# Decoder block: differential attention, state-space branch and routed mixture of experts

A Trainium2 kernel in Tile, and a series of changes to it. Each change is traced through the code, then its result is given.

The kernel projects the normalised input on the Tensor engine, computes attention and a state-space branch with a gated output, and routes the tokens to 32 experts. The experts are ranked by load, except expert 0, which takes the last rank: blocks of 128 tokens for heavy ranks use operands split into a rounded part and a remainder, and blocks of 64 tokens for light ranks put gate and up values on partitions 0 to 63 and 64 to 127 of one PSUM tile. Expert weights stream through seven SBUF slots, loaded on the `SP` queue, while PSUM holds six `pg` accumulators and two `pm` scratch tiles. Finished blocks are scattered into `acc` by one-hot matmuls, and `For_i` handles tokens beyond the fixed capacities. Tracked tile dependencies insert the semaphore waits, and `Stream` adds scheduling edges that keep the weight chunks in order.

## The inputs

The reference program's inputs, by name, type and shape:

~~~text
x: float32 [1, 512, 1024]
c: float32 [1, 1024]
w_ada: float32 [1, 1024, 6144]
b_ada: float32 [1, 6144]
norm1_g: float32 [1, 1024]
w_in: float32 [1, 1024, 2048]
lq1: float32 [1, 64]
lk1: float32 [1, 64]
lq2: float32 [1, 64]
lk2: float32 [1, 64]
subln_g: float32 [1, 128]
ssm_a_re: float32 [1, 32, 64]
ssm_a_im: float32 [1, 32, 64]
ssm_log_dt: float32 [1, 32]
ssm_b_re: float32 [1, 32, 64, 16]
ssm_b_im: float32 [1, 32, 64, 16]
ssm_c_re: float32 [1, 32, 16, 64]
ssm_c_im: float32 [1, 32, 16, 64]
ssm_d: float32 [1, 512]
w_glu: float32 [1, 512, 512]
b_glu: float32 [1, 512]
w_out: float32 [1, 1024, 1024]
norm2_g: float32 [1, 1024]
w_router: float32 [1, 1024, 32]
b_router: float32 [1, 32]
w1: float32 [1, 32, 1024, 2048]
b1: float32 [1, 32, 2048]
w2: float32 [1, 32, 1024, 1024]
b2: float32 [1, 32, 1024]
final_g: float32 [1024]
~~~

## The kernel

This version passes the check below. Parts that the changes do not touch are left out, as marked.

~~~python
import math
from contextlib import ExitStack
import concourse.bass as bass
import concourse.tile as tile
from concourse import mybir
from concourse._compat import with_exitstack
F32 = mybir.dt.float32
F32R = mybir.dt.float32r
BF16 = mybir.dt.bfloat16
I32 = mybir.dt.int32
U32 = mybir.dt.uint32
AF = mybir.ActivationFunctionType
OP = mybir.AluOpType
AX = mybir.AxisListType
DRAM = bass.MemoryType.DRAM
PSUM = bass.MemoryType.PSUM
P = 128
D = 1024
KT = 8
S = 512
NT = 4
H = 4
G = 32
GP = 16
CW = 16
T = 8
J = 64
NE = 32
EPS = 1e-6
SWIGLU_LIMIT = 7.0
NHEAVY = 13
NRAW = 7
AHEAD = 3
LAMBDA_INIT = 0.8 - 0.6 * math.exp(-0.3 * 0)
RND = 12582912.0
TWO_PI = 2.0 * math.pi
PI_A = 6.28125
PI_B = float.fromhex('0x1.fb5p-10')
PI_C = TWO_PI - PI_A - PI_B
@with_exitstack
def decoder_block_kernel(ctx: ExitStack, tc: tile.TileContext, A, out):
    nc = tc.nc
    V, ACT, PE, POOL, SP = nc.vector, nc.scalar, nc.tensor, nc.gpsimd, nc.sync
    cst = ctx.enter_context(tc.tile_pool(name="cst", bufs=1))
    ring = ctx.enter_context(tc.tile_pool(name="ring", bufs=1, reuse_waits="tile"))
    drm = ctx.enter_context(tc.tile_pool(name="drm", bufs=1, space=DRAM))
    def raw_tile():
        return ring.tile([P, 2048], F32, name="raw", tag="raw", bufs=4)
    ident = cst.tile([P, P], F32, name="ident")
    ones = cst.tile([P, P], F32, name="ones")
    V.memset(ones, 1.0)
    h2_d = drm.tile([S, D], F32, name="h2_d")
    x1_d = drm.tile([S, D], F32, name="x1_d")
    mod_d = drm.tile([4, D], F32, name="mod_d")
    pre_ctx = ExitStack()
    pre = pre_ctx.enter_context(tc.tile_pool(name="pre", bufs=1))
    att_ctx = ExitStack()
    att = att_ctx.enter_context(tc.tile_pool(name="att", bufs=1, side="right"))
    pp_ctx = ExitStack()
    pp = pp_ctx.enter_context(tc.tile_pool(name="pp", bufs=1, space=PSUM))
    turn_hl = dict(A=-1, B=0)
    def split_tile(t, dt=F32R):
        return ring.tile([P, 2048], dt, name="h" + t, tag="h" + t, bufs=dict(A=3, B=3)[t])
    def hl_tile(t, dt=F32R):
        turn_hl[t] = (turn_hl[t] + 1) % 4
        n = dict(A=3, B=3)[t]
        if turn_hl[t] < n:
            return split_tile(t, dt)
        return pre.tile([P, 2048], dt, name="hl" + t, tag="hl" + t, bufs=4 - n)
    def ps_mm():
        return pp.tile([P, 512], F32, name="mm", tag="mm", bufs=2)
    def ps_tp():
        return pp.tile([P, 512], F32, name="tp", tag="tp", bufs=2)
    def ps_sa():
        return pp.tile([P, 512], F32, name="sa", tag="sa", bufs=3)
    def ps_gv():
        return pp.tile([P, 512], F32, name="gv", tag="gv", bufs=1)
    def t2():
        return att.tile([P, 512], F32, name="t2", tag="T2", bufs=4)
    def t4(*shape):
        return pre.tile([P] + list(shape or (D,)), F32, name="t4", tag="T4", bufs=3)
    def tt(o, a, b, op):
        V.tensor_tensor(o, a, b, op=op)
    def small(name):
        return att.tile([P, GP], F32, name=name)
    def cmul(orr, oi, ar, ai, br, bi, t1):
        tt(t1, ai, bi, OP.mult)
        tt(orr, ar, br, OP.mult)
        tt(orr, orr, t1, OP.subtract)
        tt(t1, ai, br, OP.mult)
        tt(oi, ar, bi, OP.mult)
        tt(oi, oi, t1, OP.add)
    jp = att.tile([P, P], I32, name="jp", tag="T2", bufs=4)
    POOL.iota(jp, pattern=[[1, P]], base=0, channel_multiplier=-1)
    qT = att.tile([P, H, S], F32, name="qT")
    kTt = att.tile([P, H, S], F32, name="kTt")
    vt = att.tile([P, NT, 512], F32, name="vt")
    V.tensor_scalar(ident, jp, 0.0, None, op0=OP.is_equal)
    identb = att.tile([P, P], BF16, name="identb")
    V.tensor_copy(identb, ident)
    maskb = att.tile([P, P], BF16, name="maskb")
    V.tensor_scalar(maskb, jp, 0.0, -1e30, op0=OP.is_gt, op1=OP.mult)
    vec = pre.tile([32, P], F32, name="vec", tag="ga", bufs=1)
    ACT.dma_start(vec[0:8], A['c'].rearrange("o (k p) -> (o k) p", p=P))
    xts = []
    for t2_ in range(2):
        xt = pre.tile([P, 2, D], F32, name="xt", tag="xt", bufs=2)
# ... lines 108 to 111 left out
    vec2 = att.tile([41, P], F32, name="vec2", tag="T2", bufs=4)
    ldt = pre.tile([GP, 2], F32, name="ldt")
# ... lines 114 to 118 left out
    vg = att.tile([4, P], F32, name="vg", tag="T2", bufs=4)
# ... lines 120 to 122 left out
    bt = att.tile([P, 2, GP, CW], F32, name="bt", tag="T2", bufs=4)
    ctt = att.tile([P, 2, GP, CW], F32, name="ctt")
# ... lines 125 to 128 left out
    col = pre.tile([P, 32], F32, name="col")
    V.tensor_copy(col, pv[:, 0:32])
    c_col, n1_col, bsh, bsc = col[:, 0:8], col[:, 8:16], col[:, 16:24], col[:, 24:32]
    cs = pre.tile([P, KT], F32, name="cs")
# ... lines 133 to 135 left out
    csz = att.tile([P, KT, 32], F32, name="csz")
# ... lines 137 to 142 left out
    col2 = pre.tile([P, 41], F32, name="col2")
    V.tensor_copy(col2, pv2[:, 0:41])
    are, aim, bglu_col, sub_col, dsk = col2[:, 0:16], col2[:, 16:32], col2[:, 32:36], col2[:, 36:37], col2[:, 37:41]
    hbg = pre.tile([P, 4], F32, name="hbg")
    V.tensor_scalar(hbg, bglu_col, 0.5, None, op0=OP.mult)
    sub08 = pre.tile([P, 1], F32, name="sub08")
    V.tensor_scalar(sub08, sub_col, 1.0 - LAMBDA_INIT, None, op0=OP.mult)
    mhalf = pre.tile([P, 4], F32, name="mhalf")
    V.memset(mhalf, -0.5)
    edt = pre.tile([GP, 2], F32, name="edt")
    ACT.activation(edt, ldt, AF.Exp)
    dtb = pre.tile([GP, 2, 64], F32, name="dtb", tag="ga", bufs=1)
# ... lines 155 to 159 left out
    ss = pre.tile([P, NT], F32, name="ss")
    rstd = pre.tile([P, NT], F32, name="rstd")
# ... lines 162 to 168 left out
    w_in = A['w_in'][0].rearrange("(k p) n -> p k n", p=P)
    def proj_weights(c0, permute=False):
        w = raw_tile()
        wv = w.rearrange("p (k n) -> p k n", n=256)
# ... lines 173 to 183 left out
    u_d = drm.tile([4, T, P, J], F32, name="u_d")
# ... lines 185 to 194 left out
    hh = pre.tile([P, KT, S], F32R, name="hh", tag="hh")
    hl = pre.tile([P, KT, S], F32R, name="hl", tag="hlo")
    ab = pre.tile([P, 2, KT], F32, name="ab")
    psu = [ps_gv()] + [ps_sa() for _ in range(3)]
    def modulation(kp):
# ... lines 200 to 210 left out
        ga = pre.tile([P, 2, 256], F32, name="ga", tag="T4", bufs=3)
# ... lines 212 to 229 left out
    def features(k):
        for f in range(4):
            fs_ = slice((f % 2) * P, (f % 2 + 1) * P)
            a, b = uw[f // 2][0][:, k, fs_], uw[f // 2][1][:, k, fs_]
            PE.matmul(psu[f], a, hh[:, k], start=(k == 0), stop=False)
            PE.matmul(psu[f], a, hl[:, k], start=False, stop=False)
            PE.matmul(psu[f], b, hh[:, k], start=False, stop=(k == KT - 1))
# ... lines 237 to 252 left out
    pw = pre.tile([P, 2, T, GP], F32, name="pw", tag="pw", bufs=1)
    tmp = pre.tile([P, 4, GP], F32, name="tmp", tag="tmp", bufs=1)
# ... lines 255 to 258 left out
    def cpow(o, n, a, b):
        bc = (lambda z: pw[:, z, b:b + 1].to_broadcast([P, n, GP]))
        cmul(pw[:, 0, o:o + n], pw[:, 1, o:o + n], pw[:, 0, a:a + n], pw[:, 1, a:a + n],
             bc(0), bc(1), tmp[:, 0:n])
# ... lines 263 to 269 left out
    un = pre.tile([P, 2, 2, GP], F32, name="un", tag="un", bufs=1)
# ... lines 271 to 289 left out
    bb = att.tile([P, 2, GP, CW], F32, name="bb")
    t16 = t2()[:, 0:256].rearrange("p (g c) -> p g c", c=CW)
    def bro(x):
        return x[:, :, None].to_broadcast([P, GP, CW])
    cmul(bb[:, 0], bb[:, 1], bt[:, 0], bt[:, 1], bro(fr), bro(fi), t16)
    bb1 = att.tile([P, 2, GP, CW], F32, name="bb1", tag="T2", bufs=4)
# ... lines 296 to 298 left out
    for kp in range(4):
# ... lines 300 to 304 left out
        features(2 * kp + 1)
    def outer(dst, x, part, sign, q4, pw):
        gs = slice(4 * q4, 4 * q4 + 4)
        d4 = dst.rearrange("p (g t c) -> p g t c", t=T, c=CW)
# ... lines 309 to 334 left out
    pwr = pre.tile([P, 2, T, GP], F32, name="pwr", tag="ga", bufs=1)
    for i in range(T):
        V.tensor_copy(pwr[:, :, i], pw[:, :, T - 1 - i])
    FT = [hl_tile("B", F32) for _ in range(2)]
# ... lines 339 to 350 left out
    ut = pre.tile([P, G, J], F32, name="ut", tag="xt", bufs=2)
# ... lines 352 to 354 left out
    def U(g):
        return ut[:, g]
    for i, n in enumerate(('ssm_c_re', 'ssm_c_im')):
        ct = pre.tile([P, 4, 2, 64], F32, name="ct", tag="T4", bufs=3)
# ... lines 359 to 370 left out
    lq = att.tile([1, 4, 64], F32, name="lq", tag="T2", bufs=4)
    for i, n in enumerate(('lq1', 'lk1', 'lq2', 'lk2')):
        POOL.dma_start(lq[:, i], A[n])
    lp = att.tile([1, 2, 64], F32, name="lp", tag="T2", bufs=4)
    V.tensor_tensor(lp, lq[:, 0::2], lq[:, 1::2], op=OP.mult)
    ls = pre.tile([1, 2], F32, name="ls")
# ... lines 377 to 383 left out
    nlam = pre.tile([P, 1], F32, name="nlam")
    V.tensor_copy(nlam, pl[:, 0:1])
    sx = hl_tile("B", F32).rearrange("p (z g j) -> p z g j", z=2, j=J)
    st = pre.tile([P, 2, GP, J], F32, name="st", tag="T8", bufs=1)
# ... lines 388 to 415 left out
    def mod_rows(b2):
# ... lines 417 to 430 left out
        mrow = att.tile([P, 512], F32, name="mrow", tag="T2", bufs=4)
# ... lines 432 to 435 left out
    def ev_q(half):
        return lambda f, ps: ACT.activation(qT[:, 2 * half + f], ps, AF.Copy, scale=0.125)
    def ev_k(half):
        return lambda f, ps: ACT.activation(kTt[:, 2 * half + f], ps, AF.Copy)
# ... lines 440 to 450 left out
    def some_rows(n):
        for _ in range(n):
            if later_rows and next(later_rows[0], 0) == 0:
                later_rows.pop(0)
    wr = pre.tile([P, KT, NE], F32, name="wr", tag="pw", bufs=1)
    ACT.dma_start(wr, A['w_router'][0].rearrange("(k p) n -> p k n", p=P))
    br = pre.tile([1, NE], F32, name="br")
    ACT.dma_start(br, A['b_router'])
    mask = cst.tile([P, NT, NE], BF16, name="mask")
    Gt = cst.tile([P, NT, NE], F32, name="Gt")
    wo = A['w_out'][0].rearrange("(k p) n -> p k n", p=P)
    WOH, WOL = [], []
# ... lines 463 to 477 left out
    def attend(i, h, pr, sm2):
        nk = (i + 1) * P
        qs = slice(i * P, (i + 1) * P)
        mx = pre.tile([P, 4], F32, name="mx", tag="mx", bufs=3)
# ... lines 482 to 502 left out
    def attend_pair(i, half, prs, sm4):
        nk = (i + 1) * P
        qs = slice(i * P, (i + 1) * P)
        mx = pre.tile([P, 4], F32, name="mx", tag="mx", bufs=3)
        ra = pre.tile([P, 4], F32, name="ra", tag="mx", bufs=3)
# ... lines 508 to 532 left out
    def attend_tile(i, half):
        sm4 = pre.tile([P, 2, 2], F32, name="sm4", tag="sm4", bufs=3)
        hs = slice(2 * half, 2 * half + 2)
        pav = ps_gv()[:, 0:256]
        pr2 = hl_tile("A", F32) if i < 2 else pre.tile([P, 2048], F32, name="pr", tag="xt", bufs=2)
# ... lines 538 to 546 left out
        so = pre.tile([P, 2], F32, name="so", tag="so", bufs=2)
        ro = pre.tile([P, 2], F32, name="ro", tag="ro", bufs=2)
# ... lines 549 to 567 left out
    def split_first():
        for h in range(2):
            ACT.activation(mh[:, h], qT[:, h], AF.Copy)
            V.tensor_tensor(ml[:, h], qT[:, h], mh[:, h].bitcast(F32), op=OP.subtract)
    def out_tile(t):
        ts = slice(t * P, (t + 1) * P)
        xh_ = pre.tile([P, 2 * D], F32, name="xh", tag="xt", bufs=2)
# ... lines 575 to 587 left out
        s2 = pre.tile([P, 2], F32, name="s2", tag="s2", bufs=2)
# ... lines 589 to 595 left out
        r2 = pre.tile([P, 2], F32, name="r2", tag="r2", bufs=2)
# ... lines 597 to 604 left out
    def route(t, xh_, r2):
# ... lines 606 to 614 left out
        lg = pre.tile([P, 5, NE], F32, name="lg", tag="ga", bufs=1)
        m8 = pre.tile([P, 16], F32, name="m8", tag="m8", bufs=2)
# ... lines 617 to 631 left out
    imp_d = drm.tile([P, 512], F32, name="imp_d")
    M = []
    def impulse_first():
# ... lines 635 to 639 left out
        bbp = pre.tile([P, 2, GP, 32], F32, name="bbp", tag="T4", bufs=3)
# ... lines 641 to 643 left out
        dd = pre.tile([P, 5, CW], F32, name="dd", tag="ga", bufs=1)
# ... lines 645 to 649 left out
    def impulse(bbp, dd):
# ... lines 651 to 657 left out
        p4 = ps.rearrange("p (q n) -> p q n", q=4)
        V.tensor_tensor(p4[:, :, 0:CW], p4[:, :, 0:CW], dd, op=OP.add)
        im = t4(512)
        ACT.activation(im.rearrange("p (n q) -> p q n", q=4), p4, AF.Copy)
        SP.dma_start(imp_d, im)
        for h in range(2):
# ... lines 664 to 667 left out
    y_d = drm.tile([4, T, P, J], F32, name="y_d")
    def y_block(q4):
        ys = t4(512).rearrange("p (i a j) -> p i a j", a=2, j=J)
        for a in range(2):
            ps = ps_mm()
            sl = slice(64 * a, 64 * (a + 1))
            for i in range(4):
                gp = 4 * q4 + i
                g = 2 * gp + a
                for h in range(2):
                    o = ps[64 * h:64 * h + 64, i * J:(i + 1) * J]
                    PE.matmul(o, M[i // 2].rearrange("p (b n q) -> p b n q", b=4, q=4)
                              [:, 2 * (i % 2) + a, 64 * h:64 * h + 64, q4], U(g), start=True, stop=False)
                for z in range(2):
                    for h in range(2):
                        o = ps[64 * h:64 * h + 64, i * J:(i + 1) * J]
                        c0 = gp * P + 64 * h
                        PE.matmul(o, EE[z][sl, c0:c0 + 64], st[sl, z, gp], start=False, stop=(z == 1))
            ACT.activation(ys[:, :, a], ps[:, 0:256].rearrange("p (i j) -> p i j", j=J), AF.Copy)
        SP.dma_start(y_d[q4].rearrange("t (c g) j -> (t c) (g j)", g=8), ys.rearrange("p i a j -> p (i a j)"))
    def glu(f):
        ps = ps_mm()
        for k in range(4):
            PE.matmul(ps, wg[:, k, f * P:(f + 1) * P], zt[:, k], start=(k == 0), stop=(k == 3))
        sg = t4(512)
        ACT.activation(sg, ps, AF.Tanh, bias=hbg[:, f:f + 1], scale=0.5)
        V.tensor_scalar(sg, sg, 0.5, 0.5, op0=OP.mult, op1=OP.add)
        V.tensor_tensor(sg, sg, zt[:, f], op=OP.mult)
        sv = sg.rearrange("p (t j) -> p t j", t=T)
        ov = mh[:, 4 + f].rearrange("p (j t) -> p t j", t=T)
        ACT.activation(ov, sv, AF.Copy)
        V.tensor_tensor(ml[:, 4 + f].rearrange("p (j t) -> p t j", t=T), sv, ov.bitcast(F32),
                        op=OP.subtract)
    first_impulse = impulse_first()
    mh = pre.tile([P, KT, S], F32R, name="mh", tag="hh")
    ml = pre.tile([P, KT, S], F32R, name="ml", tag="hlo")
    proj_T(wq0, ev_q(0))
    proj_T(proj_weights(768), ev_k(1))
    EE = [hl_tile("B", F32) for _ in range(2)]
# ... lines 707 to 731 left out
    zt = pre.tile([P, 4, 512], F32, name="zt", tag="T8", bufs=1)
# ... lines 733 to 747 left out
    more = ctx.enter_context(tc.tile_pool(name="more", bufs=1, side="right"))
# ... lines 749 to 753 left out
    def weight_tile():
        if turn[0] < 0:
            return loop_weights()
        turn[0] += 1
        if (turn[0] - 1) % NRAW >= NRAW - 4:
            return raw_tile()
        return more.tile([P, 2048], F32, name="raw2", tag="raw2", bufs=NRAW - 4)
    def load(eidx, c):
        w = weight_tile()
        SP.dma_start(w, w1r[eidx, c] if c < 8 else w2r[eidx, c - 8])
        return w
    early = {c: load(0, c) for c in range(7)}
    wi = more.tile([P, 256], I32, name="wi", tag="gg", bufs=1)
    POOL.iota(wi, pattern=[[1, 256]], base=0, channel_multiplier=-1)
    tri = more.tile([P, 256], BF16, name="tri")
    V.tensor_scalar(tri, wi, 0.0, None, op0=OP.is_ge)
    iot = more.tile([P, 512], F32, name="iot")
    POOL.iota(iot, pattern=[[1, 512]], base=0, channel_multiplier=0, allow_small_or_imprecise_dtypes=True)
    io1 = iot[:, None, 1:P + 1]
    io2, io128 = (iot[:, None, i:i + 64].to_broadcast([P, 2, 64]) for i in (1, 129))
    pcol = more.tile([P, NT], F32, name="pcol")
    POOL.iota(pcol, pattern=[[P, NT]], base=0, channel_multiplier=1, allow_small_or_imprecise_dtypes=True)
    ecol = more.tile([P, 2], F32, name="ecol")
    for i in range(4):
        V.tensor_scalar(ecol[32 * i:32 * i + 32, 0:1], pcol[32 * i:32 * i + 32, 0:1], -32.0 * i, None, op0=OP.add)
    b1r = more.tile([P, D], F32, name="b1r", tag="gg", bufs=1)
    for u in range(2):
# ... lines 781 to 783 left out
    b1t = more.tile([P, D], F32R, name="b1t")
    ACT.activation(b1t, b1r, AF.Copy)
    for u in range(2):
        o = 64 * u + 32
        V.tensor_tensor(b1t[o:o + 32], b1r[o:o + 32], b1t[o:o + 32].bitcast(F32), op=OP.subtract)
    rt = pre.tile([24, P], F32, name="rt", tag="ga", bufs=1)
    for i, v in enumerate((mod_d[2:3], A['norm2_g'], mod_d[1:2])):
# ... lines 791 to 793 left out
    rtc = pre.tile([P, 3, KT], F32, name="rtc", tag="un", bufs=1)
# ... lines 795 to 800 left out
    br2 = pre.tile([P, NE], F32, name="br2", tag="tmp", bufs=1)
    V.tensor_copy(br2, pbr[:, 0:NE])
    V.tensor_tensor(wr, wr, rtc[:, 0, :, None].to_broadcast([P, KT, NE]), op=OP.mult)
    g1b = pre.tile([P, D], F32, name="g1b", tag="T4", bufs=3)
    SP.dma_start(g1b, mod_d[0:1].to_broadcast([P, D]))
    rows = pre.tile([P, 2, D], F32, name="rows", tag="T8", bufs=1)
# ... lines 807 to 812 left out
    halves = {}
    def split(w):
        if id(w) in halves:
            return halves.pop(id(w))
        wh, wl = split_tile("A"), split_tile("B")
        ACT.activation(wh, w, AF.Copy)
        V.tensor_tensor(wl, w, wh.bitcast(F32), op=OP.subtract)
        return wh, wl
# ... lines 821 to 827 left out
    mp = ctx.enter_context(tc.tile_pool(name="mp", bufs=1, space=PSUM, reuse_waits="tile"))
    def ps_g():
        if turn[0] < 0:
            return ps_m()
        return mp.tile([P, 512], F32, name="pg", tag="pg", bufs=6)
    def ps_m():
        return mp.tile([P, 512], F32, name="pm", tag="pm", bufs=2)
    tb0 = more.tile([P, NT, 4], F32R, name="tb0")
    V.tensor_copy(tb0[:, :, 2:4], pcol[:, :, None].to_broadcast([P, NT, 2]))
    mo = None
    def slots_of(oh, light, posc, pat, tab, width, pool):
# ... lines 839 to 844 left out
        ms = pool.tile([P, 66], F32, name="ms", tag="ms", bufs=2 if pool is mo else 1)
        V.tensor_copy(ms[:, 0:width], pm[:, 0:width])
        tid = pool.tile([P, 1], U32, name="tid", tag="tid", bufs=2 if pool is mo else 1)
# ... lines 848 to 850 left out
    first_t = more.tile([P, D], F32R, name="first_t", tag="gg", bufs=1)
    oh0 = first_t[:, 0:512].rearrange("p (t q) -> p t q", t=NT)
    pos_t = first_t[:, 512:640].rearrange("p (t e) -> p t e", t=NT)
    first_ms = more.tile([P, 4], F32, name="first_ms")
    first_id = more.tile([P, 1], U32, name="first_id")
# ... lines 856 to 866 left out
    ACT.activation(tb0[:, :, 0:1], Gt[:, :, 0:1], AF.Copy)
    V.tensor_tensor(tb0[:, :, 1:2], Gt[:, :, 0:1], tb0[:, :, 0:1].bitcast(F32), op=OP.subtract)
    for t in range(NT):
        PE.matmul(pmg[:, 0:2], oh0[:, t], tb0[:, t, 0:2], start=(t == 0), stop=(t == NT - 1))
    V.tensor_copy(first_ms[:, 0:2], pmg[:, 0:2])
    def first_gate(ms, g):
        V.tensor_tensor(g, ms[:, 0:1], ms[:, 1:2], op=OP.add)
    pre_ctx.close()
    mo = ctx.enter_context(tc.tile_pool(name="mo", bufs=1, reuse_waits="tile"))
    acc = mo.tile([P, NT, D], F32, name="acc")
# ... lines 877 to 879 left out
    def prepare(r, light, posc, ghi, selc, pat, tab, width, found=None):
        B = Block()
        B.rank, B.light = r, light
        z = "l" if light else "h"
        B.meta = meta = mo.tile([P, 4], F32, name="meta", tag="meta" + z, bufs=3)
        if found is None:
            found = slots_of(mo.tile([P, NT, P], F32R, name="oh", tag="oh", bufs=1), light, posc, pat, tab, width, mo)
        ms, tid = found
        n = 64 if light else P
        B.units = {}
        xg = mo.tile([P, D], F32, name="xg", tag="xg", bufs=2)
        POOL.indirect_dma_start(out=xg[0:n], out_offset=None, in_=h2_d[:, :],
                                in_offset=bass.IndirectOffsetOnAxis(ap=tid[0:n, :1], axis=0))
        B.gate = meta[:, 0:1]
        ghi(ms, B.gate)
        V.tensor_copy(meta[:, 1:2], ms[:, width - 2:width - 1])
        B.xg, B.n, B.selc = xg, n, selc
        return B
    def rows_of(B):
        z, n = ("l", 2) if B.light else ("h", 1)
        B.oT = mo.tile([P, 512], F32R, name="oT", tag="oT" + z, bufs=n)
        V.tensor_scalar(B.oT, iot, B.meta[:, 1:2], None, op0=OP.is_equal)
    def prepare2(B):
        light, xg, n, selc = B.light, B.xg, B.n, B.selc
        if light:
            xT = mo.tile([P, KT, 64], F32, name="xTl", tag="xTl", bufs=2)
            B.aT = mo.tile([P, KT, 64], F32, name="aTl", tag="aTl", bufs=2)
            pt = ps_m()
            for k in range(KT):
                PE.transpose(pt[:, k * 64:(k + 1) * 64], xg[0:64, k * P:(k + 1) * P], ident[0:64, 0:64])
            ACT.activation(xT, pt.rearrange("p (k q) -> p k q", q=64), AF.Copy)
        else:
            B.sel = mo.tile([P, P], F32R, name="sel", tag="sel", bufs=2)
            V.tensor_scalar(B.sel, ones, selc, None, op0=OP.mult)
            xT = mo.tile([P, 2, KT, P], F32R, name="xT", tag="xT", bufs=1)
            B.aT = mo.tile([P, 2, KT, P], F32R, name="aT", tag="aT", bufs=1)
            for hf in range(2):
                pt = ps_m()
                for k in range(4):
                    kk_ = 4 * hf + k
                    PE.transpose(pt[:, k * P:(k + 1) * P], xg[:, kk_ * P:(kk_ + 1) * P], ident)
                pv4 = pt.rearrange("p (k q) -> p k q", q=P)
                ks = slice(4 * hf, 4 * hf + 4)
                ACT.activation(xT[:, 0, ks], pv4, AF.Copy)
                V.tensor_tensor(xT[:, 1, ks], pv4, xT[:, 0, ks].bitcast(F32), op=OP.subtract)
        B.xT = xT
        return B
    class Stream:
        last = None
        def __init__(self):
            self.first = True
        def matmul(self, *args, **kw):
            ins = PE.matmul(*args, **kw)
            if Stream.last is not None and self.first:
                tc.add_manual_dep(ins.ins, Stream.last.ins.name,
                                  mybir.DependencyInfo(mybir.DependencyClass.NoSync, mybir.DependencyReason.DATA),
                                  reason="the order of the chunks")
            self.first = False
            Stream.last = ins
            return ins
    def up_heavy(B, k, wh, wl, pss):
        ST = Stream()
        if k == 0:
            for u in range(2):
                us = slice(64 * u, 64 * u + 64)
                for half in range(2):
                    PE.matmul(pss[2 * u + half], B.sel[us], b1t[us, half * 512:(half + 1) * 512],
                              start=True, stop=False)
        for n in range(4):
            ns = slice(n * 512, (n + 1) * 512)
            ST.matmul(pss[n], B.xT[:, 0, k], wh[:, ns], start=False, stop=False)
            ST.matmul(pss[n], B.xT[:, 0, k], wl[:, ns], start=False, stop=False)
        for n in range(4):
            ST.matmul(pss[n], B.xT[:, 1, k], wh[:, n * 512:(n + 1) * 512], start=False, stop=(k == KT - 1))
    def up_light(B, k, w, pss):
        ST = Stream()
        for half in range(2):
            for u in range(2):
                o = u * D + half * 512
                ST.matmul(pss[half][64 * u:64 * u + 64], B.xT[:, k], w[:, o:o + 512],
                          start=(k == 0), stop=(k == KT - 1))
    def down_heavy(B, j, wh, wl, pss):
        ST = Stream()
        for i in range(2):
            k = 2 * j + i
            for n in range(2):
                ns = slice(i * D + n * 512, i * D + (n + 1) * 512)
                ST.matmul(pss[n], B.aT[:, 0, k], wh[:, ns], start=(k == 0), stop=False)
                ST.matmul(pss[n], B.aT[:, 0, k], wl[:, ns], start=False, stop=False)
            for n in range(2):
                ns = slice(i * D + n * 512, i * D + (n + 1) * 512)
                ST.matmul(pss[n], B.aT[:, 1, k], wh[:, ns], start=False, stop=(k == KT - 1))
    def down_light(B, j, w, pss):
        ST = Stream()
        for i in range(2):
            k = 2 * j + i
            for n in range(2):
                B.last = ST.matmul(pss[0][64 * n:64 * n + 64], B.aT[:, k], w[:, i * D + n * 512:i * D + (n + 1) * 512],
                                   start=(k == 0), stop=(k == KT - 1))
    def am_tile(name):
        return mo.tile([P, 512], F32, name=name, tag="am", bufs=4)
    def unit(gate_p, up_p, gm, um, res):
        V.tensor_scalar(gm, gate_p, SWIGLU_LIMIT, None, op0=OP.min)
        V.tensor_scalar(um, up_p, SWIGLU_LIMIT, -SWIGLU_LIMIT, op0=OP.min, op1=OP.max)
        ACT.activation(gm, gm, AF.Gelu_apprx_sigmoid)
        V.scalar_tensor_tensor(res, um, 1.0, gm, op0=OP.add, op1=OP.mult)
    def by_partition(t, k):
        return t.rearrange("s (j p i) -> s j i p", j=2, i=2)[:, k // 2, k % 2]
    def act_heavy(B, half, gate_p, up_p):
        gm, um = am_tile("gm"), am_tile("um")
        unit(gate_p, up_p, gm, um, um)
        B.units[half] = um
    def turn_heavy(B, half):
        pt = ps_m()
        for k in range(4):
            PE.transpose(pt[:, k * P:(k + 1) * P], by_partition(B.units[half], k), ident)
        u4 = pt.rearrange("p (k q) -> p k q", q=P)
        fs = slice(4 * half, 4 * half + 4)
        hi, lo = B.aT[:, 0, fs, :], B.aT[:, 1, fs, :]
        ACT.activation(hi, u4, AF.Copy)
        V.tensor_tensor(lo, u4, hi.bitcast(F32), op=OP.subtract)
    def leave_light(B, pss):
        for half in range(2):
            B.units[half] = gu = am_tile("gu")
            ACT.activation(gu, pss[half], AF.Copy)
    def act_light(B, half):
        pt = ps_m()
        for k in range(4):
            PE.transpose(pt[:, k * P:(k + 1) * P], by_partition(B.units[half], k), ident)
        p4 = pt.rearrange("p (k u q) -> p u k q", u=2, q=64)
        gb = am_tile("gb").rearrange("p (u k q) -> p u k q", u=2, q=64)
        V.tensor_tensor(gb, p4, bT[:, :, half, :, B.rank:B.rank + 1].to_broadcast([P, 2, 4, 64]), op=OP.add)
        unit(gb[:, 0], gb[:, 1], gb[:, 0], gb[:, 1], B.aT[:, 4 * half:4 * half + 4])
    mask4 = mo.tile([P, NT, 4, NE], BF16, name="mask4", tag="am", bufs=4)
    for t in range(NT):
        ACT.activation(mask4[:, t], mask[:, t, None].to_broadcast([P, 4, NE]), AF.Copy)
    pt_ = ps_m()
    for t in range(NT):
        PE.matmul(pt_[:, 0:2], mask4[:, t].rearrange("p a e -> p (a e)"), tri[:, 128:130],
                  start=(t == 0), stop=(t == NT - 1))
    first = prepare(31, True, None, first_gate, None, io2, tb0, 4, (first_ms, first_id))
    for t in range(1, NT):
        tc.keep_in_program_order(POOL.dma_start(acc[:, t], x1_d[t * P:(t + 1) * P]))
    g2l = mo.tile([P, 512], F32, name="g2l")
    for n in range(2):
        tc.keep_in_program_order(POOL.dma_start(g2l[64 * n:64 * n + 64],
                                                mod_d[3:4, n * 512:(n + 1) * 512].to_broadcast([64, 512])))
    V.tensor_copy(ecol[:, 1:2], pt_[:, 0:1])
    key = mo.tile([P, 4], F32, name="key")
    V.tensor_scalar(key[:, 0:1], ecol[:, 1:2], 32.0, 32.0, op0=OP.mult, op1=OP.add)
    V.tensor_tensor(key[:, 0:1], key[:, 0:1], ecol[:, 0:1], op=OP.subtract)
    V.tensor_scalar(key[:, 1:2], ecol[:, 0:1], 0.0, None, op0=OP.is_gt)
    V.tensor_tensor(key[:, 0:1], key[:, 0:1], key[:, 1:2], op=OP.mult)
    pk = ps_m()
    PE.transpose(pk[:, 0:P], key[:, 0:1].to_broadcast([P, P]), ident)
    gtm = mo.tile([P, NE], F32, name="gtm")
    V.tensor_scalar(gtm, pk[:, 0:NE], key[:, 0:1], 0.0, op0=OP.is_gt, op1=OP.add,
                    accum_out=key[:, 2:3])
    perm2 = mo.tile([P, 2, NE], F32, name="perm2")
    V.memset(perm2[0:64], 0.0)
    perm = mo.tile([P, NE], F32, name="perm")
    V.tensor_scalar(perm, iot[:, 0:NE], key[:, 2:3], None, op0=OP.is_equal)
    permr = mo.tile([P, NE], F32R, name="permr")
    V.tensor_copy(permr, perm)
    bT = mo.tile([P, 2, 2, 4, NE], F32, name="bT")
    for u in range(2):
        pb_ = ps_m()
        bu = b1t[64 * u:64 * u + 64].rearrange("e (h j p i) -> e h j i p", h=2, j=2, i=2)
        for h in range(2):
            for k in range(4):
                o = (4 * h + k) * NE
                PE.matmul(pb_[:, o:o + NE], bu[:, h, k // 2, k % 2], permr[64 * u:64 * u + 64], start=True, stop=True)
        ACT.activation(bT[:, u].rearrange("p h k r -> p (h k r)"), pb_[:, 0:256], AF.Copy)
    po = ps_m()
    for i in range(2):
        PE.matmul(po[0:1, i * NE:(i + 1) * NE], ecol[0:32, i:i + 1], perm[0:32], start=True, stop=True)
    orow = mo.tile([1, 2, NE], F32, name="orow")
    V.tensor_copy(orow, po[0:1, 0:64])
    ordi = mo.tile([1, NE], I32, name="ordi")
    V.tensor_copy(ordi, orow[:, 0])
    for i in range(2):
        V.tensor_copy(perm2[32 * i:32 * i + 32, i], perm[32 * i:32 * i + 32])
    prepare2(first)
    pg2 = mo.tile([P, NT, 2, NE], F32, name="pg2", tag="am", bufs=4)
    V.tensor_copy(pg2[:, :, 0], pos_t.bitcast(F32))
# ... lines 1065 to 1068 left out
    pgT = mo.tile([64, 512], F32, name="pgT", tag="am", bufs=4)
# ... lines 1070 to 1075 left out
    posr = mo.tile([P, NT, NE], F32, name="posr")
    V.tensor_copy(posr, prv[:, 0])
    tb = mo.tile([P, NT, 66], F32R, name="tb")
# ... lines 1079 to 1081 left out
    g2b = more.tile([P, D], F32, name="g2b", tag="gg", bufs=1)
    tc.keep_in_program_order(POOL.dma_start(g2b, mod_d[3:4].to_broadcast([P, D])))
    def gates_by_expert():
        GT = mo.tile([32, 512], F32, name="GT", tag="am", bufs=4)
        pgt = ps_m()
        for t in range(NT):
            PE.transpose(pgt[0:32, t * P:(t + 1) * P], Gt[:, t], ident)
        V.tensor_copy(GT, pgt[0:32])
        return GT
    pend = []
    def down_bias(n):
        ns = slice(n * 512, (n + 1) * 512)
        b2r = mo.tile([32, 512], F32, name="b2r", tag="am", bufs=4)
        SP.dma_start(b2r, A['b2'][0, :, ns])
        V.tensor_tensor(b2r, b2r, g2b[0:32, ns], op=OP.mult)
        GT = gates_by_expert()
# ... lines 1098 to 1101 left out
    def gated(B, pss):
        rows_of(B)
        def rows(ps, g, hi, lo):
            gy = am_tile("gy")
            V.scalar_tensor_tensor(gy, ps, B.gate, g, op0=OP.mult, op1=OP.mult)
            ACT.activation(hi, gy, AF.Copy)
            V.tensor_tensor(lo, gy, hi.bitcast(F32), op=OP.subtract)
        if B.light:
            yy = mo.tile([P, 2, 512], F32R, name="yyl", tag="yyl", bufs=2)
# ... lines 1111 to 1117 left out
        else:
            yy = mo.tile([P, 2, D], F32R, name="yy", tag="yy", bufs=1)
# ... lines 1120 to 1123 left out
    alone = [0]
    def scatter(t, last):
        ps = [ps_g(), ps_g()] if alone[0] and t % 2 else [ps_m(), ps_m()]
        ts = slice(t * P, (t + 1) * P)
        mms = [(n, B.oT[:, ts], yy[:, z, n * 512:(n + 1) * 512])
               for B, yy in pend if not B.light for n in range(2) for z in range(2)]
        mms += [(n, B.oT[:, ts], yy[:, n]) for B, yy in pend if B.light for n in range(2)]
        seen = [0, 0]
        for n, oT, rows in mms:
            seen[n] += 1
            PE.matmul(ps[n], oT, rows, start=(seen[n] == 1), stop=(2 * seen[n] == len(mms)))
        for n in range(2):
            ns = slice(n * 512, (n + 1) * 512)
            V.tensor_tensor(acc[:, t, ns], acc[:, t, ns], ps[n], op=OP.add)
        if last:
            pend.clear()
    def beyond_block(eidx, B):
        turn[0] -= 1 << 20
        def loaded(c):
            w = split_tile("A", F32)
            half, kp2 = divmod(c, 4)
            if half == 2:
                SP.dma_start(w.rearrange("p (k n) -> p k n", n=D), w2v[eidx, :, 2 * kp2:2 * kp2 + 2, :])
            else:
                for i in range(2):
                    SP.dma_start(w[:, i * D:(i + 1) * D].rearrange("p (u n) -> p u n", u=2),
                                 w1v[eidx, :, 2 * kp2 + i, :, half * 512:(half + 1) * 512])
            return split(w)
        for half in range(3):
            pss = [ps_m(), ps_m()]
            if half < 2:
                for u in range(2):
                    us = slice(64 * u, 64 * u + 64)
                    PE.matmul(pss[u], B.sel[us], b1t[us, half * 512:(half + 1) * 512], start=True, stop=False)
            x = B.xT if half < 2 else B.aT
            for kp2 in range(4):
                wh, wl = loaded(4 * half + kp2)
                for i in range(2):
                    k = 2 * kp2 + i
                    for n in range(2):
                        ns = slice(i * D + n * 512, i * D + (n + 1) * 512)
                        PE.matmul(pss[n], x[:, 0, k], wh[:, ns], start=(half == 2 and k == 0), stop=False)
                        PE.matmul(pss[n], x[:, 0, k], wl[:, ns], start=False, stop=False)
                    for n in range(2):
                        ns = slice(i * D + n * 512, i * D + (n + 1) * 512)
                        PE.matmul(pss[n], x[:, 1, k], wh[:, ns], start=False, stop=(k == KT - 1))
            if half == 2:
                gated(B, pss)
                break
            gm, um = am_tile("gm"), am_tile("um")
            unit(pss[0], pss[1], gm, um, um)
            pt = ps_m()
            for k in range(4):
                PE.transpose(pt[:, k * P:(k + 1) * P], um[:, k * P:(k + 1) * P], ident)
            u4 = pt.rearrange("p (k q) -> p k q", q=P)
            fs = slice(4 * half, 4 * half + 4)
            ACT.activation(B.aT[:, 0, fs], u4, AF.Copy)
            V.tensor_tensor(B.aT[:, 1, fs], u4, B.aT[:, 0, fs].bitcast(F32), op=OP.subtract)
        turn[0] += 1 << 20
    def rank_block(r, light, pat):
        def ghi(ms, g):
            V.tensor_tensor(g, ms[:, r:r + 1], ms[:, 32 + r:33 + r], op=OP.add)
        return prepare(r, light, lambda t: posr[:, t, r:r + 1], ghi, perm[:, r:r + 1], pat, tb, 66)
    ov = {}
    def beyond_tables():
        caps = mo.tile([1, 2, NE], F32, name="caps")
        V.memset(caps[:, 0], 64.0)
        V.memset(caps[:, 0, 0:NHEAVY], 128.0)
        V.memset(caps[:, 0, 0:1], 192.0)
        V.tensor_tensor(caps[:, 1], orow[:, 1], caps[:, 0], op=OP.subtract)
        orw = mo.tile([1, 4, NE], F32, name="orw")
        V.tensor_scalar(orw[:, 3], caps[:, 1], 0.0, None, op0=OP.is_gt)
        for i in (128.0, 256.0, 384.0):
            V.scalar_tensor_tensor(orw[:, 3], caps[:, 1], i, orw[:, 3], op0=OP.is_gt, op1=OP.add)
        V.tensor_tensor_scan(orw[:, 0], ones[0:1, 0:NE], orw[:, 3], 0.0, op0=OP.mult, op1=OP.add)
        V.tensor_tensor(orw[:, 1], orw[:, 0], orw[:, 3], op=OP.subtract)
        V.scalar_tensor_tensor(orw[:, 1], orw[:, 1], -128.0, caps[:, 0], op0=OP.mult, op1=OP.add)
        V.tensor_copy(orw[:, 2], orow[:, 0])
        nblk = mo.tile([1, 1], I32, name="nblk")
        V.tensor_copy(nblk, orw[:, 0, NE - 1:NE])
        pb = ps_m()
        PE.matmul(pb[:, 0:96], ones[0:1, :], orw[:, 0:3].rearrange("o a r -> o (a r)"), start=True, stop=True)
        cmpm = mo.tile([P, NE], F32, name="cmpm")
        blk = mo.tile([P, 3], F32, name="blk")
        V.tensor_scalar(cmpm, pb[:, 0:32], pcol[:, 0:1], 0.0, op0=OP.is_le, op1=OP.add, accum_out=blk[:, 0:1])
        V.tensor_scalar(cmpm, iot[:, 0:NE], blk[:, 0:1], None, op0=OP.is_equal)
        cm2 = mo.tile([P, NE], F32, name="cm2")
        for z in range(2):
            V.scalar_tensor_tensor(cm2, pb[:, 32 + 32 * z:64 + 32 * z], 1.0, cmpm, op0=OP.mult, op1=OP.mult,
                                   accum_out=blk[:, 1 + z:2 + z])
        V.scalar_tensor_tensor(blk[:, 1:2], pcol[:, 0:1], 128.0, blk[:, 1:2], op0=OP.mult, op1=OP.add)
        tab = mo.tile([P, 3, NE], F32, name="tab")
        pt_ = ps_m()
        for z in range(3):
            PE.transpose(pt_[:, z * P:(z + 1) * P], blk[:, z:z + 1].to_broadcast([P, P]), ident)
        V.tensor_copy(tab, pt_[:, 0:384].rearrange("p (z b) -> p z b", z=3)[:, :, 0:NE])
        eblk = mo.tile([1, NE], I32, name="eblk")
        V.tensor_copy(eblk, tab[0:1, 2])
        ov.update(nblk=nblk, eblk=eblk, tab=tab)
    def beyond(after):
# ... lines 1224 to 1229 left out
        with tc.For_i(0, nb, 1) as it:
            eo = SP.value_load(eblk[0:1, bass.ds(it, 1)], min_val=0, max_val=NE - 1)
            cur = mo.tile([P, 2], F32, name="cur")
            V.tensor_copy(cur, tab[:, 0:2, bass.ds(it, 1)].rearrange("p z o -> p (z o)"))
            ohr = mo.tile([P, NE], F32, name="ohr")
            V.tensor_scalar(ohr, iot[:, 0:NE], cur[:, 0:1], None, op0=OP.is_equal)
            pc4 = mo.tile([P, NT, NE], F32, name="pc4", tag="am", bufs=4)
            V.tensor_tensor(pc4, posr, ohr[:, None].to_broadcast([P, NT, NE]), op=OP.mult)
            pcs = mo.tile([P, NT], F32, name="pcs")
            V.tensor_reduce(pcs, pc4, axis=AX.X, op=OP.add)
            V.tensor_scalar(pcs, pcs, cur[:, 1:2], None, op0=OP.subtract)
            pe64 = mo.tile([P, NE + 1], F32, name="pe64")
            V.scalar_tensor_tensor(pe64[:, 0:NE], perm, 1.0, ohr, op0=OP.mult, op1=OP.mult,
                                   accum_out=pe64[:, NE:NE + 1])
            def gdyn(ms, g):
                mm2 = mo.tile([P, 3, NE], F32, name="mm2")
                for z in range(2):
                    V.tensor_tensor(mm2[:, z], ms[:, 32 * z:32 * z + 32], ohr, op=OP.mult)
                V.scalar_tensor_tensor(mm2[:, 2], mm2[:, 0], 1.0, mm2[:, 1], op0=OP.mult, op1=OP.add, accum_out=g)
            bo = prepare(None, False, lambda t: pcs[:, t:t + 1], gdyn, pe64[:, NE:NE + 1], io1, tb, 66)
            prepare2(bo)
            beyond_block(eo, bo)
            for t in range(NT):
                scatter(t, t == NT - 1)
    rest = iter(range(NHEAVY, 31))
    pairs = [(r, next(rest)) for r in (31, 1, 2, 3, 4, 5, 6)]
# ... lines 1256 to 1259 left out
    def expert_id(r):
        if r not in eids:
            eids[r] = 0 if r == 31 else SP.value_load(ordi[0:1, r:r + 1], min_val=0, max_val=NE - 1)
        return eids[r]
# ... lines 1264 to 1268 left out
    def chunk(r, c):
        while len(weights) <= place[r, c]:
            z = chunks[len(weights)]
            weights.append(load(expert_id(z[0]), z[1]))
        return weights[place[r, c]]
    def split_ahead(r, c):
        w = chunk(r, c)
        if id(w) not in halves:
            halves[id(w)] = split(w)
    def next_pair(n):
        return pairs[n + 1] if n + 1 < len(pairs) else (None, None)
    def block_of(r):
        return rank_block(r, r >= NHEAVY, io2 if r >= NHEAVY else io1)
    def down_last(n, rl, L):
        nh = next_pair(n)[0]
        gl = [ps_g()]
# ... lines 1285 to 1289 left out
    def first_pair(B):
        (rb, rl), (nh, nl) = pairs[0], pairs[1]
        nxt = {}
        for r in (rb, rl):
# ... lines 1294 to 1303 left out
            if r == rb:
# ... lines 1305 to 1309 left out
                B = nxt['b']
        for z in 'hl':
            prepare2(nxt[z])
        gated(B, down_last(0, rl, B))
        return nxt['h'], None, nxt['l']
    def pair(n, B, X, L):
        (rh, rl), (nh, nl) = pairs[n], next_pair(n)
        nxt = {}
        g = [ps_g() for _ in range(2 if B.light else 4)]
        gx = [ps_g() for _ in range(2)] if X else None
        for c in range(8):
            w = chunk(rh, c)
            if B.light:
                up_light(B, c, w, g)
            else:
                wh, wl = split(w)
                up_heavy(B, c, wh, wl, g)
                if X:
                    up_light(X, c, w, gx)
                if c + AHEAD < 8:
                    split_ahead(rh, c + AHEAD)
            if c == 1 and nh is not None:
                nxt['h'] = block_of(nh)
            elif c == 3 and nl is not None:
                nxt['l'] = block_of(nl)
            elif c == 2 and n in later:
                later[n]()
            elif c >= 5:
                scatter(c - 5, False)
        if B.light:
            leave_light(B, g)
        else:
            for half in range(2):
                act_heavy(B, half, g[half], g[2 + half])
        if X:
            leave_light(X, gx)
        gl = [ps_g() for _ in range(2)]
        for c in range(8):
            up_light(L, c, chunk(rl, c), gl)
            if c == 4:
                for half in range(2):
                    act_light(B, half) if B.light else turn_heavy(B, half)
                if X:
                    for half in range(2):
                        act_light(X, half)
            if c >= 5 and not B.light:
                split_ahead(rh, 8 + c - 5)
        leave_light(L, gl)
        g = [ps_g() for _ in range(1 if B.light else 2)]
        gx = [ps_g()] if X else None
        for c in range(8, 12):
            w = chunk(rh, c)
            if B.light:
                down_light(B, c - 8, w, g)
            else:
                wh, wl = split(w)
                down_heavy(B, c - 8, wh, wl, g)
                if X:
                    down_light(X, c - 8, w, gx)
            if c == 8:
                if not B.light:
# ... lines 1371 to 1396 left out
    fgb = mo.tile([P, D], F32, name="fgb", tag="aT", bufs=1)
    SP.dma_start(fgb, bass.AP(tensor=A['final_g'].tensor, offset=A['final_g'].offset, ap=[[0, P], [1, D]]))
    nhalf = mo.tile([P, 1], F32, name="nhalf")
    V.memset(nhalf, -0.5)
    (B, yy), = pend
    def final_sums(t, with_acc):
        ps = [ps_g(), ps_g()] if with_acc else [ps_m(), ps_m()]
        if with_acc:
            for n in range(2):
                tc.keep_in_program_order(
                    PE.matmul(ps[n], ident, acc[:, t, n * 512:(n + 1) * 512], start=True, stop=False))
        return ps
# ... lines 1409 to 1419 left out
    def final_norm(t):
        sq = mo.tile([P, D], F32, name="sq", tag="xg", bufs=2)
        fs_ = mo.tile([P, 3], F32, name="fs", tag="fs", bufs=4)
# ... lines 1423 to 1431 left out
    def final_out(t):
        ts = slice(t * P, (t + 1) * P)
        for n in range(2):
            ns = slice(n * 512, (n + 1) * 512)
            V.scalar_tensor_tensor(acc[:, t, ns], rows[t][n], scale[t], fgb[:, ns], op0=OP.mult, op1=OP.mult)
            (SP, ACT)[n].dma_start(out[0, ts, ns], acc[:, t, ns])
# ... lines 1438 to 1444 left out
_INS = ['x', 'c', 'w_ada', 'b_ada', 'norm1_g', 'w_in', 'lq1', 'lk1', 'lq2', 'lk2', 'subln_g',
# ... lines 1446 to 1448 left out
def kernel(**inputs):
# ... lines 1450 to 1454 left out
    for name in _INS:
        a = np.ascontiguousarray(inputs[name])
        arrays[f"in_{name}_dram"] = a
        aps[name] = nc.dram_tensor(f"in_{name}_dram", a.shape, mybir.dt.from_np(a.dtype),
                                   kind="ExternalInput").ap()
    out = nc.dram_tensor("out_0_dram", (1, S, D), F32, kind="ExternalOutput").ap()
# ... lines 1461 to 1465 left out
~~~

## The check

Each version is built for the chip and then run in the instruction-level simulator with its race detector on. The run must end, and the outputs must be finite and agree with the reference within bounds. A version can fail by a data race (a PSUM bank conflict among them), a semaphore race, a deadlock, NaN or inf, wrong values, a read of memory that it has not written, or a refusal by the build. The simulator fills memory that was never written with NaN and refuses most reads of bytes that still belong to an earlier tile. Tile gives a tile its slot at its first write; tiles of one tag take their slots in the order in which the code first writes them, while other ready work may be reordered; a deadlock over slots is found when the kernel is built.

## Change 1, to the kernel above

~~~diff
--- before.py
+++ after.py
@@ -1042,14 +1042,14 @@
     permr = mo.tile([P, NE], F32R, name="permr")
     V.tensor_copy(permr, perm)
     bT = mo.tile([P, 2, 2, 4, NE], F32, name="bT")
+    pb_ = ps_m()
     for u in range(2):
-        pb_ = ps_m()
         bu = b1t[64 * u:64 * u + 64].rearrange("e (h j p i) -> e h j i p", h=2, j=2, i=2)
         for h in range(2):
             for k in range(4):
-                o = (4 * h + k) * NE
+                o = (8 * u + 4 * h + k) * NE
                 PE.matmul(pb_[:, o:o + NE], bu[:, h, k // 2, k % 2], permr[64 * u:64 * u + 64], start=True, stop=True)
-        ACT.activation(bT[:, u].rearrange("p h k r -> p (h k r)"), pb_[:, 0:256], AF.Copy)
+    ACT.activation(bT.rearrange("p u h k r -> p (u h k r)"), pb_, AF.Copy)
     po = ps_m()
     for i in range(2):
         PE.matmul(po[0:1, i * NE:(i + 1) * NE], ecol[0:32, i:i + 1], perm[0:32], start=True, stop=True)
~~~

The change takes one `pb_` tile before the loop over `u`, gives each `u` its own 256 columns of it, and copies all 512 columns into `bT` with one activation. Two things are to be checked: whether the sixteen ranges at `o` cover `pb_` once each in the `u h k r` order of `bT`, and whether each `start=True` matmul leaves the columns already finished in `pb_` intact.

`o = (8 * u + 4 * h + k) * NE` takes the values 0, 32, up to 480, and each matmul writes 32 columns. The sixteen ranges cover columns 0 to 511 once, in the order of `u h k r`, so the single copy has the right layout.

Every matmul is its own group with `start=True, stop=True`. A start clears has-written bits and no data, so the flags leave finished columns intact.

The stationary operand is a slice of `b1t[64 * u:64 * u + 64]`: 64 rows from partition 0 for `u = 0` and from partition 64 for `u = 1`. These are two row tiles of the array, and both write all 128 partitions of the one bank of `pb_`. The Trainium skill, page "PSUM — Partial Sum Buffer", states that different row tiles may not access one bank at the same time and that software must keep them apart. Nothing reads `pb_` between the matmul at columns 224 to 255 and the one at 256 to 287. Both are on `PE`, so no wait stands between them, and the two writes race.

Verdict: it fails with a data race.

Result: the version failed with a data race.

~~~text
PsumBankConflict: PSUM bank conflict (core 0): PE WRITE(pm_2812) and the earlier PE WRITE(pm_2812) both use PSUM bank 0, partitions 0-31, and nothing orders them: the earlier instruction is PE instruction #1419 and engine PE is only synchronized with PE instructions through #1411. PSUM collision: two Tensor Engine matmuls from different row tiles (stationary operands at SBUF partitions 0 and 64, tiling mode 64x128) write the same PSUM bank quadrant (partitions 0-127 and 0-127) without ordering. The PE array runs different row tiles of one tiling mode concurrently; on trn2 this is NRT error 1004 (PSUM_COLLISION) at 4 or more fp32 columns per matmul and silently wrong sums at 1-2 columns. Order the two with a semaphore wait, or put them on different banks. (neuron-cc's scheduler fences such pairs, in a pass concourse does not run; Tile serializes the accesses to each PSUM bank.)
[cut]
~~~

## Change 2, to the kernel above

~~~diff
--- before.py
+++ after.py
@@ -776,6 +776,16 @@
     ecol = more.tile([P, 2], F32, name="ecol")
     for i in range(4):
         V.tensor_scalar(ecol[32 * i:32 * i + 32, 0:1], pcol[32 * i:32 * i + 32, 0:1], -32.0 * i, None, op0=OP.add)
+    is0 = more.tile([P, 1], F32, name="is0")
+    V.tensor_scalar(is0, ecol[:, 0:1], 0.0, None, op0=OP.is_equal)
+    selrow = {}
+    for light in (False, True):
+        sr_ = more.tile([P, P], F32, name="selrow%d" % light)
+        V.memset(sr_, 1.0)
+        if light:
+            V.memset(sr_[0:64, 64:128], 0.0)
+            V.memset(sr_[64:128, 0:64], 0.0)
+        selrow[light] = sr_
     b1r = more.tile([P, D], F32, name="b1r", tag="gg", bufs=1)
     for u in range(2):
         for a in range(2):
@@ -877,9 +887,9 @@
     SP.dma_start(acc[:, 0], x1_d[0:P])
     class Block:
         pass
-    def prepare(r, light, posc, ghi, selc, pat, tab, width, found=None):
+    def prepare(light, posc, ghi, selc, pat, tab, width, found=None):
         B = Block()
-        B.rank, B.light = r, light
+        B.light = light
         z = "l" if light else "h"
         B.meta = meta = mo.tile([P, 4], F32, name="meta", tag="meta" + z, bufs=3)
         if found is None:
@@ -901,6 +911,9 @@
         V.tensor_scalar(B.oT, iot, B.meta[:, 1:2], None, op0=OP.is_equal)
     def prepare2(B):
         light, xg, n, selc = B.light, B.xg, B.n, B.selc
+        sel = mo.tile([P, P], F32R, name="sel", tag="sel%d" % light, bufs=2)
+        V.tensor_scalar(sel, selrow[light], selc, None, op0=OP.mult)
+        B.sel = sel
         if light:
             xT = mo.tile([P, KT, 64], F32, name="xTl", tag="xTl", bufs=2)
             B.aT = mo.tile([P, KT, 64], F32, name="aTl", tag="aTl", bufs=2)
@@ -909,8 +922,6 @@
                 PE.transpose(pt[:, k * 64:(k + 1) * 64], xg[0:64, k * P:(k + 1) * P], ident[0:64, 0:64])
             ACT.activation(xT, pt.rearrange("p (k q) -> p k q", q=64), AF.Copy)
         else:
-            B.sel = mo.tile([P, P], F32R, name="sel", tag="sel", bufs=2)
-            V.tensor_scalar(B.sel, ones, selc, None, op0=OP.mult)
             xT = mo.tile([P, 2, KT, P], F32R, name="xT", tag="xT", bufs=1)
             B.aT = mo.tile([P, 2, KT, P], F32R, name="aT", tag="aT", bufs=1)
             for hf in range(2):
@@ -953,11 +964,14 @@
             ST.matmul(pss[n], B.xT[:, 1, k], wh[:, n * 512:(n + 1) * 512], start=False, stop=(k == KT - 1))
     def up_light(B, k, w, pss):
         ST = Stream()
+        if k == 0:
+            for half in range(2):
+                PE.matmul(pss[half], B.sel, b1t[:, half * 512:(half + 1) * 512], start=True, stop=False)
         for half in range(2):
             for u in range(2):
                 o = u * D + half * 512
                 ST.matmul(pss[half][64 * u:64 * u + 64], B.xT[:, k], w[:, o:o + 512],
-                          start=(k == 0), stop=(k == KT - 1))
+                          start=False, stop=(k == KT - 1))
     def down_heavy(B, j, wh, wl, pss):
         ST = Stream()
         for i in range(2):
@@ -1007,9 +1021,8 @@
         for k in range(4):
             PE.transpose(pt[:, k * P:(k + 1) * P], by_partition(B.units[half], k), ident)
         p4 = pt.rearrange("p (k u q) -> p u k q", u=2, q=64)
-        gb = am_tile("gb").rearrange("p (u k q) -> p u k q", u=2, q=64)
-        V.tensor_tensor(gb, p4, bT[:, :, half, :, B.rank:B.rank + 1].to_broadcast([P, 2, 4, 64]), op=OP.add)
-        unit(gb[:, 0], gb[:, 1], gb[:, 0], gb[:, 1], B.aT[:, 4 * half:4 * half + 4])
+        gm, um = (am_tile(z)[:, 0:256].rearrange("p (k q) -> p k q", q=64) for z in ("gm", "um"))
+        unit(p4[:, 0], p4[:, 1], gm, um, B.aT[:, 4 * half:4 * half + 4])
     mask4 = mo.tile([P, NT, 4, NE], BF16, name="mask4", tag="am", bufs=4)
     for t in range(NT):
         ACT.activation(mask4[:, t], mask[:, t, None].to_broadcast([P, 4, NE]), AF.Copy)
@@ -1017,7 +1030,7 @@
     for t in range(NT):
         PE.matmul(pt_[:, 0:2], mask4[:, t].rearrange("p a e -> p (a e)"), tri[:, 128:130],
                   start=(t == 0), stop=(t == NT - 1))
-    first = prepare(31, True, None, first_gate, None, io2, tb0, 4, (first_ms, first_id))
+    first = prepare(True, None, first_gate, is0, io2, tb0, 4, (first_ms, first_id))
     for t in range(1, NT):
         tc.keep_in_program_order(POOL.dma_start(acc[:, t], x1_d[t * P:(t + 1) * P]))
     g2l = mo.tile([P, 512], F32, name="g2l")
@@ -1039,17 +1052,6 @@
     V.memset(perm2[0:64], 0.0)
     perm = mo.tile([P, NE], F32, name="perm")
     V.tensor_scalar(perm, iot[:, 0:NE], key[:, 2:3], None, op0=OP.is_equal)
-    permr = mo.tile([P, NE], F32R, name="permr")
-    V.tensor_copy(permr, perm)
-    bT = mo.tile([P, 2, 2, 4, NE], F32, name="bT")
-    for u in range(2):
-        pb_ = ps_m()
-        bu = b1t[64 * u:64 * u + 64].rearrange("e (h j p i) -> e h j i p", h=2, j=2, i=2)
-        for h in range(2):
-            for k in range(4):
-                o = (4 * h + k) * NE
-                PE.matmul(pb_[:, o:o + NE], bu[:, h, k // 2, k % 2], permr[64 * u:64 * u + 64], start=True, stop=True)
-        ACT.activation(bT[:, u].rearrange("p h k r -> p (h k r)"), pb_[:, 0:256], AF.Copy)
     po = ps_m()
     for i in range(2):
         PE.matmul(po[0:1, i * NE:(i + 1) * NE], ecol[0:32, i:i + 1], perm[0:32], start=True, stop=True)
@@ -1183,7 +1185,7 @@
     def rank_block(r, light, pat):
         def ghi(ms, g):
             V.tensor_tensor(g, ms[:, r:r + 1], ms[:, 32 + r:33 + r], op=OP.add)
-        return prepare(r, light, lambda t: posr[:, t, r:r + 1], ghi, perm[:, r:r + 1], pat, tb, 66)
+        return prepare(light, lambda t: posr[:, t, r:r + 1], ghi, perm[:, r:r + 1], pat, tb, 66)
     ov = {}
     def beyond_tables():
         caps = mo.tile([1, 2, NE], F32, name="caps")
@@ -1246,7 +1248,7 @@
                 for z in range(2):
                     V.tensor_tensor(mm2[:, z], ms[:, 32 * z:32 * z + 32], ohr, op=OP.mult)
                 V.scalar_tensor_tensor(mm2[:, 2], mm2[:, 0], 1.0, mm2[:, 1], op0=OP.mult, op1=OP.add, accum_out=g)
-            bo = prepare(None, False, lambda t: pcs[:, t:t + 1], gdyn, pe64[:, NE:NE + 1], io1, tb, 66)
+            bo = prepare(False, lambda t: pcs[:, t:t + 1], gdyn, pe64[:, NE:NE + 1], io1, tb, 66)
             prepare2(bo)
             beyond_block(eo, bo)
             for t in range(NT):
~~~

The change adds the light blocks' gate and up biases through a `B.sel` matmul in `up_light`, and removes `bT`, `permr` and the add in `act_light`. Two things are to be checked: whether that matmul puts the right expert's bias in every element of `pss` to which the `start=False` matmuls add, and whether the four `am` slots suffice with `gm` and `um` beside `B.units`.

`ecol` holds the partition modulo 32, so `perm[:, r:r + 1]` is one on the four partitions of the expert of rank `r`, and `is0` on those of expert 0, which `expert_id(31)` returns for `first`. As `up_heavy` reads it, `b1t` has bias `u` in rows `64 * u` to `64 * u + 63`, rounded values and then remainders. `selrow[True]` is one only in the two diagonal 64 by 64 blocks, so output partitions `64 * u` to `64 * u + 63` sum rows of bias `u` alone. That matmul writes all 128 partitions and 512 columns of `pss[half]` first, so every later addition has its bias below it.

`leave_light` fills two `am` slots, and `gm` and `um` take the other two. `units[0]` is released by its four transposes and `gm` and `um` by `unit`, none of which waits for half 1. `turn_heavy` has already read its `um` tiles before `act_light(X, half)`.

Per partition, `mo` loses 3200 bytes and gains 2048, while `more` gains 1024 plus `is0`, so the two pools together do not grow.

Verdict: it passes the check.

Result: the version passed the check.

## Change 3, to the kernel above

~~~diff
--- before.py
+++ after.py
@@ -1047,9 +1047,9 @@
         bu = b1t[64 * u:64 * u + 64].rearrange("e (h j p i) -> e h j i p", h=2, j=2, i=2)
         for h in range(2):
             for k in range(4):
-                o = (4 * h + k) * NE
+                o = (8 * u + 4 * h + k) * NE
                 PE.matmul(pb_[:, o:o + NE], bu[:, h, k // 2, k % 2], permr[64 * u:64 * u + 64], start=True, stop=True)
-        ACT.activation(bT[:, u].rearrange("p h k r -> p (h k r)"), pb_[:, 0:256], AF.Copy)
+    ACT.activation(bT.rearrange("p u h k r -> p (u h k r)"), pb_, AF.Copy)
     po = ps_m()
     for i in range(2):
         PE.matmul(po[0:1, i * NE:(i + 1) * NE], ecol[0:32, i:i + 1], perm[0:32], start=True, stop=True)
~~~

The change offsets the matmul columns `o` by `8 * u * NE` and replaces the two copies into `bT` with one after the loop, while `pb_ = ps_m()` stays inside it. Two things are to be checked: whether the column order given by `o` matches the `u h k r` order of `bT`, and whether all 512 columns of the `pb_` that the activation reads have been written.

`o = (8 * u + 4 * h + k) * NE` runs from 0 to 224 for `u = 0` and from 256 to 480 for `u = 1`. With 32 columns for each matmul this is the `u h k r` order of `bT`, so the numbering itself agrees with the flattened copy.

`pb_ = ps_m()` is executed once for each `u`, so the two passes fill two different `pm` tiles. The first gets columns 0 to 255, and no instruction reads it. The second gets columns 256 to 511 only. After the loop the name `pb_` means the second tile, and `ACT.activation(bT.rearrange("p u h k r -> p (u h k r)"), pb_, AF.Copy)` reads all 512 of its columns.

Columns 0 to 255 of that tile have no writer: a `start=True` matmul writes its own 32 columns, and clearing has-written bits writes no data. The activation therefore reads bytes that earlier tiles left in the bank; `pt_` and `pk`, earlier tiles of the tag, wrote at most 128 columns. On a chip `bT[:, 0]` would hold those leftovers as biases, and the simulator refuses the read.

Verdict: it reads memory that it has not written, or goes out of bounds.

Result: the version read memory that it had not written, or went out of bounds.

~~~text
RuntimeError: Attempt to read data for psum tensor pm_2821 (id: 150) accessed memory that's potentially conflicting with
  - tp_2687 (line 73, id: 141)
  - pm_2801 (line 834, id: 148)
~~~

## Change 4, to the kernel above

~~~diff
--- before.py
+++ after.py
@@ -1042,8 +1042,8 @@
     permr = mo.tile([P, NE], F32R, name="permr")
     V.tensor_copy(permr, perm)
     bT = mo.tile([P, 2, 2, 4, NE], F32, name="bT")
+    pb_ = ps_m()
     for u in range(2):
-        pb_ = ps_m()
         bu = b1t[64 * u:64 * u + 64].rearrange("e (h j p i) -> e h j i p", h=2, j=2, i=2)
         for h in range(2):
             for k in range(4):
~~~

The change moves `pb_ = ps_m()` ahead of the loop over `u`, so that both passes write and copy columns 0 to 255 of one tile. Two things are to be checked: whether the matmuls for `u = 1` are held until the activation for `u = 0` has read `pb_`, and whether their `start=True` makes them overwrite the earlier values rather than add to them.

The eight matmuls of `u = 0` write `pb_` at `o` from 0 to 224, and `ACT.activation(bT[:, u].rearrange("p h k r -> p (h k r)"), pb_[:, 0:256], AF.Copy)` inside the loop reads those 256 columns. It waits for all eight. The matmuls of `u = 1` write the same columns of the same tile, so they are tracked as writes after that read, and `PE` waits on `ACT`. This also separates the two row tiles: operands at partitions 0 and 64 share the bank of `pb_`, but the first eight matmuls have completed before the ninth begins. Within one `u` all operands use the same 64 rows.

Each matmul has `start=True, stop=True`. A start clears the bank's has-written bits and overwrites the elements that it addresses, so the values of `u = 1` replace those of `u = 0`. Columns finished under an earlier `k` lose only their bits, and no `start=False` matmul follows that would depend on them. The second activation then reads complete values into `bT[:, 1]`, apart from `bT[:, 0]`.

Verdict: it passes the check.

Result: the version passed the check.
